# LayerNorm mean in the raw Bass kernel: residual tiles summed on the Vector engine, then two fp32 matmuls instead of sixteen float32r ones

A Trainium2 kernel in raw Bass, reviewed for correctness before it was run.

## The reference

~~~python
import math
import jax
import jax.numpy as jnp
from jax import lax
import numpy as np
D_MODEL = 1024
BATCH = 1
SEQ = 512
DEPTH = 2
N_HEADS = 4
HEAD_DIM = D_MODEL // N_HEADS
BLOCK = 128
D_FF = 2816
N_EXPERTS = 8
TOP_K = 2
D_FF_EXPERT = D_FF // 4
PLE_DIM = 256
N_A = DEPTH // 2
N_B = DEPTH - N_A
N_DENSE = (DEPTH + 1) // 2
N_MOE = DEPTH // 2
DEEPNORM_ALPHA = (2.0 * DEPTH) ** 0.25
DEEPNORM_BETA = (8.0 * DEPTH) ** -0.25
FORGET_BIAS_INIT = 2.0
LN_EPS = 1e-5
kernel_name = "yoco_stickbreak_fox_moe_deepnorm"
def layer_norm(x, g, b):
    xf = x.astype(jnp.float32)
    mu = jnp.mean(xf, axis=-1, keepdims=True)
    var = jnp.mean(jnp.square(xf - mu), axis=-1, keepdims=True)
    y = (xf - mu) * lax.rsqrt(var + LN_EPS) * g.astype(jnp.float32) + b.astype(jnp.float32)
    return y.astype(x.dtype)
def split_heads(t):
    b, s, _ = t.shape
    return t.reshape(b, s, N_HEADS, HEAD_DIM).transpose(0, 2, 1, 3)
def merge_heads(o):
    b, h, s, dh = o.shape
    return o.transpose(0, 2, 1, 3).reshape(b, s, h * dh)
def stick_breaking_attention(q, k, v):
    b, h, s_len, _ = q.shape
    nb = s_len // BLOCK
    scale = 1.0 / math.sqrt(HEAD_DIM)
    r = jnp.arange(BLOCK)
    tri_in = (r[:, None] > r[None, :]).astype(jnp.float32)
    outs = []
    for bi in range(nb):
        lo, hi = bi * BLOCK, (bi + 1) * BLOCK
        nk = bi + 1
        z = jnp.einsum('bhqd,bhkd->bhqk', q[:, :, lo:hi], k[:, :, :hi]).astype(jnp.float32) * scale
        mask = jnp.arange(hi)[None, :] < (lo + r)[:, None]
        log_1m = jnp.where(mask, -jax.nn.softplus(z), 0.0)
        lb = log_1m.reshape(b, h, BLOCK, nk, BLOCK)
        tail_in = jnp.einsum('bhqnj,js->bhqns', lb, tri_in)
        rb = jnp.arange(nk)
        tri_x = (rb[:, None] > rb[None, :]).astype(jnp.float32)
        tail_x = jnp.einsum('bhqm,mn->bhqn', jnp.sum(lb, axis=-1), tri_x)
        tail = (tail_in + tail_x[..., None]).reshape(b, h, BLOCK, hi)
        a = jnp.where(mask, jnp.exp(jax.nn.log_sigmoid(z) + tail), 0.0)
        outs.append(jnp.einsum('bhqk,bhkd->bhqd', a.astype(v.dtype), v[:, :, :hi]))
    return merge_heads(jnp.concatenate(outs, axis=2))
def forgetting_attention(q, k, v, c):
    s_len = q.shape[2]
    nb = s_len // BLOCK
    scale = 1.0 / math.sqrt(HEAD_DIM)
    r = jnp.arange(BLOCK)
    outs = []
    for bi in range(nb):
        lo, hi = bi * BLOCK, (bi + 1) * BLOCK
        z = jnp.einsum('bhqd,bhkd->bhqk', q[:, :, lo:hi], k[:, :, :hi]).astype(jnp.float32) * scale
        z = z + c[:, :, lo:hi, None] - c[:, :, None, :hi]
        mask = jnp.arange(hi)[None, :] <= (lo + r)[:, None]
        w = jax.nn.softmax(jnp.where(mask, z, -jnp.inf), axis=-1)
        outs.append(jnp.einsum('bhqk,bhkd->bhqd', w.astype(v.dtype), v[:, :, :hi]))
    return merge_heads(jnp.concatenate(outs, axis=2))
def swiglu(x, w_gu, w_down):
    g, u = jnp.split(x @ w_gu, 2, axis=-1)
    return (jax.nn.silu(g) * u) @ w_down
def moe_swiglu(x, w_router, w_gu, w_down):
    logits = jnp.einsum('bsd,de->bse', x, w_router).astype(jnp.float32)
    top_val, top_idx = lax.top_k(logits, TOP_K)
    gates = jax.nn.softmax(top_val, axis=-1)
    gate_full = jnp.einsum('bsk,bske->bse', gates,
                           jax.nn.one_hot(top_idx, N_EXPERTS, dtype=jnp.float32))
    gate_full = gate_full.astype(x.dtype)
    out = jnp.zeros_like(x)
    for e in range(N_EXPERTS):
        out = out + gate_full[..., e:e + 1] * swiglu(x, w_gu[e], w_down[e])
    return out
def setup_inputs(seed: int = 0) -> dict:
    key = jax.random.key(seed)
    ks = jax.random.split(key, 20)
    d = D_MODEL
    f32 = jnp.float32
    sd = d ** -0.5
    beta = DEEPNORM_BETA
    nrm = lambda k, shape: jax.random.normal(k, shape, f32)
    x = nrm(ks[0], (BATCH, SEQ, d))
    p = nrm(ks[1], (DEPTH, BATCH, SEQ, PLE_DIM))
    qkv_col_scale = jnp.concatenate([jnp.ones((2 * d,), f32), jnp.full((d,), beta, f32)])
    a_w_qkv = nrm(ks[2], (N_A, d, 3 * d)) * sd * qkv_col_scale
    a_w_o = nrm(ks[3], (N_A, d, d)) * sd * beta
    kvf_col_scale = jnp.concatenate([jnp.ones((d,), f32), jnp.full((d,), beta, f32),
                                     jnp.ones((N_HEADS,), f32)])
    kvf_w = nrm(ks[4], (d, 2 * d + N_HEADS)) * sd * kvf_col_scale
    kvf_b_f = FORGET_BIAS_INIT + 0.1 * nrm(ks[5], (N_HEADS,))
    b_w_q = nrm(ks[6], (N_B, d, d)) * sd
    b_w_o = nrm(ks[7], (N_B, d, d)) * sd * beta
    ffn_w_gu = nrm(ks[8], (N_DENSE, d, 2 * D_FF)) * sd
    ffn_w_down = nrm(ks[9], (N_DENSE, D_FF, d)) * (D_FF ** -0.5) * beta
    moe_w_router = nrm(ks[10], (N_MOE, d, N_EXPERTS)) * sd
    moe_w_gu = nrm(ks[11], (N_MOE, N_EXPERTS, d, 2 * D_FF_EXPERT)) * sd
    moe_w_down = nrm(ks[12], (N_MOE, N_EXPERTS, D_FF_EXPERT, d)) * (D_FF_EXPERT ** -0.5) * beta
    ple_w_proj = nrm(ks[13], (DEPTH, PLE_DIM, d)) * (PLE_DIM ** -0.5) * beta
    ple_w_gate = nrm(ks[14], (DEPTH, d, d)) * sd
    ln_g = 1.0 + 0.02 * nrm(ks[15], (DEPTH, 2, d))
    ln_b = 0.02 * nrm(ks[16], (DEPTH, 2, d))
    return {"x": x, "p": p, "a_w_qkv": a_w_qkv, "a_w_o": a_w_o,
            "kvf_w": kvf_w, "kvf_b_f": kvf_b_f, "b_w_q": b_w_q, "b_w_o": b_w_o,
            "ffn_w_gu": ffn_w_gu, "ffn_w_down": ffn_w_down,
            "moe_w_router": moe_w_router, "moe_w_gu": moe_w_gu, "moe_w_down": moe_w_down,
            "ple_w_proj": ple_w_proj, "ple_w_gate": ple_w_gate,
            "ln_g": ln_g, "ln_b": ln_b}
def reference(x, p, a_w_qkv, a_w_o, kvf_w, kvf_b_f, b_w_q, b_w_o,
              ffn_w_gu, ffn_w_down, moe_w_router, moe_w_gu, moe_w_down,
              ple_w_proj, ple_w_gate, ln_g, ln_b):
    d = D_MODEL
    k_sh = v_sh = c_sh = None
    for i in range(DEPTH):
        if i < N_A:
            q, k, v = jnp.split(x @ a_w_qkv[i], 3, axis=-1)
            mix = stick_breaking_attention(split_heads(q), split_heads(k), split_heads(v))
            mix = mix @ a_w_o[i]
        else:
            if i == N_A:
                kvf = x @ kvf_w
                k_sh = split_heads(kvf[..., :d])
                v_sh = split_heads(kvf[..., d:2 * d])
                log_f = jax.nn.log_sigmoid(kvf[..., 2 * d:].astype(jnp.float32)
                                           + kvf_b_f.astype(jnp.float32))
                c_sh = jnp.cumsum(log_f.transpose(0, 2, 1), axis=-1)
            j = i - N_A
            q = split_heads(x @ b_w_q[j])
            mix = forgetting_attention(q, k_sh, v_sh, c_sh) @ b_w_o[j]
        x = layer_norm(DEEPNORM_ALPHA * x + mix, ln_g[i, 0], ln_b[i, 0])
        if i % 2 == 0:
            ff = swiglu(x, ffn_w_gu[i // 2], ffn_w_down[i // 2])
        else:
            ff = moe_swiglu(x, moe_w_router[i // 2], moe_w_gu[i // 2], moe_w_down[i // 2])
        x = layer_norm(DEEPNORM_ALPHA * x + ff, ln_g[i, 1], ln_b[i, 1])
        x = x + (p[i] @ ple_w_proj[i]) * jax.nn.sigmoid(x @ ple_w_gate[i])
    return x
_drawn_inputs = setup_inputs
def setup_inputs(seed=0):
    import zlib
    import numpy as np
    out = dict(_drawn_inputs(seed))
    spreads = {}
    factors = {'kvf_b_f': 64.0}
    for name, (base, spread) in spreads.items():
        noise = np.random.default_rng([zlib.crc32(name.encode()), seed]).standard_normal(out[name].shape)
        drawn = base * np.exp(spread * noise) if base else spread * noise
        out[name] = jnp.asarray(drawn.astype(out[name].dtype))
    for name, factor in factors.items():
        out[name] = (out[name] * factor).astype(out[name].dtype)
    return out
~~~

## The kernel before

This version passed the check below.

Parts that the change does not touch are left out, as marked.

~~~python
from contextlib import ExitStack
import concourse.bass as bass
from concourse import mybir
F32 = mybir.dt.float32
R32 = mybir.dt.float32r
U32 = mybir.dt.uint32
I32 = mybir.dt.int32
ACT = mybir.ActivationFunctionType
ALU = mybir.AluOpType
AX = mybir.AxisListType
P = 128
SEQ = 512
D = 1024
KD = D // P
TT = SEQ // P
H = 4
DH = D // H
DT = DH // P
FF = 2816
KF = FF // P
NE = 8
FE = 704
FC = (3 * P, FE - 3 * P)
KE = -(-FE // P)
FE_LAST = FE - (KE - 1) * P
PD = 256
KP = PD // P
DEPTH = 2
ALPHA = (2.0 * DEPTH) ** 0.25
SCALE = 1.0 / float(DH) ** 0.5
EPS = 1e-5
NEG = -1e30
BIG = 3e38
RAW = 4
SPLIT = 2
DEEP = 4
CH = 1536
WID = [SEQ - n * P for n in range(TT)]
OFF = [sum(WID[:n]) for n in range(TT)]
TRI = sum(WID)
PHASES = [
# ... lines 42 to 46 left out
BASE, SIZE, COUNT, NEXT_SIZE = {}, {}, {}, {}
# ... lines 48 to 52 left out
CHUNKS = _at
assert all(b % RAW == 0 for b in BASE.values())
PROJ_BANKS = [(0, 2, 6, 4), (0, 2, 0, 2)]
SLOT_TILES = (NE + 1) * TT
# ... lines 57 to 67 left out
SLOTS = 6
# ... lines 69 to 86 left out
EARLY = ("q0", "o0", "gu", "gate0", "q1", "o1")
VALUES = ("v0", "v1")
LAG = 3
GATED = {"gu": 0, "gate0": KF, "gate1": KF + KD}
def ahead_of(name, j, q):
    if name in EARLY and isinstance(q, int) and RAW * q + j < BASE[name] + 2:
        return [j + 2] if j == 0 else []
    return [j + 1]
def quads(eng, name, step, peel=False):
    first, rounds = BASE[name] // RAW, COUNT[name] // RAW
    start = 1 if name in EARLY else 0
# ... lines 98 to 110 left out
def build(nc, x, p, a_w_qkv, a_w_o, kvf_w, kvf_b_f, b_w_q, b_w_o, ffn_w_gu, ffn_w_down,
          moe_w_router, moe_w_gu, moe_w_down, ple_w_proj, ple_w_gate, ln_g, ln_b, out):
    with ExitStack() as ctx:
# ... lines 114 to 122 left out
            place[0] += (n + 31) // 32 * 32
            return t
        def sem(name):
            return ctx.enter_context(nc.semaphore(name))
        x_exact = sb("x_exact", [P, KD, SEQ])
        work0 = place[0]
        x_hi = sb("x_hi", [P, KD, SEQ], R32)
        x_lo = sb("x_lo", [P, KD, SEQ], R32)
        raw = [sb(f"raw{i}", [P, CH]) for i in range(RAW)]
        w_hi = [sb(f"w_hi{i}", [P, CH], R32) for i in range(SPLIT)]
        w_lo = [sb(f"w_lo{i}", [P, CH], R32) for i in range(SPLIT)]
        ring = raw + [at(f"ring{i}", [P, CH], F32, base + 6 * i * 1024) for i in range(SLOTS - RAW)]
        ident = sb("ident", [P, P])
        ones = sb("ones", [P, P])
        mean_f = sb("mean_f", [P, P])
        mean_r = sb("mean_r", [P, P], R32)
        neg_ones = sb("neg_ones", [P, P], R32)
        neg_incl = sb("neg_incl", [P, P], R32)
        cum = sb("cum", [P, P])
        keep = sb("keep", [P, P])
        floor_a = sb("floor_a", [P, P])
        clip_b = sb("clip_b", [P, P])
        ln_rows = sb("ln_rows", [64, P])
        ln_cols = sb("ln_cols", [P, 64])
        w_f = sb("w_f", [P, KD, H])
        w_r = sb("w_r", [P, KD, NE])
        b_f = sb("b_f", [P, H])
        zb = at("zb", [P, TRI], F32, place[0])
        ln_a = at("ln_a", [P, TRI], F32, place[0])
        sp_wide = at("sp_wide", [P, SEQ], F32, place[0] + 4 * TRI)
        g_row = at("g_row", [P, D], F32, place[0])
        p_tok = sb("p_tok", [P, TT, PD])
        f_row = at("f_row", [H, SEQ], F32, place[0])
        b_row = at("b_row", [P, D], F32, place[0])
        h_tmp = [sb(f"h_tmp{i}", [P, SEQ]) for i in range(2)]
        eps = sb("eps", [P, 1])
        head_rows = sb("head_rows", [P, H])
        f_abs = sb("f_abs", [P, TT, H])
        f_pre = sb("f_pre", [P, TT, H])
        neg_max = sb("neg_max", [P, TT])
        row_sum = sb("row_sum", [P, TT])
        row_inv = sb("row_inv", [P, TT])
        logits = sb("logits", [P, TT, NE])
        top = sb("top", [P, TT, NE])
        top_at = sb("top_at", [P, TT, NE], U32)
        top_f = sb("top_f", [P, TT, 2])
        g_diff = sb("g_diff", [P, TT])
        g_exp = sb("g_exp", [P, TT])
        g_sum = sb("g_sum", [P, TT])
        g_one = sb("g_one", [P, TT])
        g_two = sb("g_two", [P, TT])
# ... lines 174 to 183 left out
        G = (place[0] + 63) // 64 * 64
        KB = 1024
# ... lines 186 to 248 left out
        WB = [(m + 1) * P for m in range(TT)]
        OB = [sum(WB[:m]) for m in range(TT)]
        bank = [ctx.enter_context(nc.psum_tensor(f"bank{i}", [P, 512], F32)) for i in range(8)]
        x_dram = nc.dram_tensor("x_dram", (SEQ, D), F32, kind="Internal").ap()
        y_dram = nc.dram_tensor("y_dram", (2 * SEQ + P, D), F32, kind="Internal").ap()
# ... lines 254 to 259 left out
        out_stored = sem("out_stored")
        hi_ready = sem("hi_ready")
        lo_ready = sem("lo_ready")
        chunk_done = sem("chunk_done")
        drained = sem("drained")
        out_hi = sem("out_hi")
        gated = sem("gated")
        hidden = sem("hidden")
        built = sem("built")
        consts = sem("consts")
        turned = sem("turned")
        turned_out = sem("turned_out")
        turned_hi = sem("turned_hi")
        turned_lo = sem("turned_lo")
        summed = sem("summed")
        y_hi_ready = sem("y_hi_ready")
        mean_done = sem("mean_done")
        centred = sem("centred")
        squared = sem("squared")
        var_done = sem("var_done")
        std_ready = sem("std_ready")
        rstd_ready = sem("rstd_ready")
        normed = sem("normed")
        shifted = sem("shifted")
        affine = sem("affine")
        x_ready = sem("x_ready")
        embedded = sem("embedded")
        proj_out = sem("proj_out")
        ple_step = sem("ple_step")
        z_done = sem("z_done")
        absed = sem("absed")
# ... lines 291 to 377 left out
        BUILT = 8
        CONSTS = 2
# ... lines 380 to 496 left out
        def _(pool):
# ... lines 498 to 516 left out
            pool.iota(place_f[:, :, :], pattern=[[SEQ, 2], [P, TT]], base=0, channel_multiplier=1,
                      allow_small_or_imprecise_dtypes=True).then_inc(built, 1)
            pool.wait_ge(mix_lo, 2 * KD)
            pool.iota(lane_ids[:, :], pattern=[[1, P]], base=0, channel_multiplier=0,
                      allow_small_or_imprecise_dtypes=True).then_inc(built, 1)
            pool.iota(tile_ids[:, :], pattern=[[1, SLOT_TILES]], base=0, channel_multiplier=0,
                      allow_small_or_imprecise_dtypes=True).then_inc(built, 1)
            pool.iota(spare[:, :], pattern=[[0, 1]], base=2 * SEQ, channel_multiplier=1,
                      allow_small_or_imprecise_dtypes=True).then_inc(built, 1)
            pool.wait_ge(list_ready, 1)
            pool.wait_ge(rows_stored, 16)
# ... lines 528 to 557 left out
        def _(pe):
# ... lines 559 to 568 left out
            def free_of(value):
                if not isinstance(value, int) or value > 0:
                    pe.wait_ge(drained, value)
            def tiles(name, m_hi, m_lo, ahead=0, slots=SPLIT, arriving=None, between={}, mixed_before=None):
                def step(q, i, j, last):
# ... lines 574 to 612 left out
                        between[4 * i + j]()
                quads(pe, name, step)
            def value_chunk(l, c):
                weights(BASE[VALUES[l]] // RAW + c // RAW, c % RAW)
                if c % 2 == 0 and (l or c):
                    pe.wait_ge(v_ready, 2 * H * l + 2 * (c // 2))
                for t in range(TT):
                    for k in range(4):
                        w, kk = slice(k * 256, (k + 1) * 256), c % 2 * 4 + k
                        mm = mm3(bank[4 + t // 2][:, t % 2 * 256:(t % 2 + 1) * 256], x_hi[:, kk, t * P:(t + 1) * P],
                                 x_lo[:, kk, t * P:(t + 1) * P], w_hi[c % 2][:, w], w_lo[c % 2][:, w],
                                 kk == 0 and t % 2 == 0, kk == KD - 1)
                    if t == 1 and c % 2:
                        mm.then_inc(v_half, 1)
                mm.then_inc(chunk_done, 1)
            def mean(n, k):
                name, per = (("o0", 1), ("down", 2), ("o1", 1))[n]
                pe.wait_ge(drained, DRAINED[name] + per * (k + 1))
                pe.matmul(bank[4][:, :], mean_r[:, :], x_hi[:, k, :], start=k == 0, stop=False)
                mm = pe.matmul(bank[4][:, :], mean_r[:, :], x_lo[:, k, :], start=False, stop=k == KD - 1)
                if k == KD - 1:
                    mm.then_inc(mean_done, 1)
            def variance(n):
                for k in range(KD):
                    pe.wait_ge(squared, KD * n + k + 1)
                    pe.matmul(bank[5][:, :], mean_f[:, :], sq[k % 2][:, :], start=k == 0, stop=k == KD - 1
                              ).then_inc(var_done, 1)
            def turn_p(layer):
                pe.wait_ge(p_loaded, 16 * (layer + 1))
                for k in range(KP):
                    for t in range(TT):
                        mm = pe.transpose(bank[6 + k][:, t * P:(t + 1) * P], p_tok[:, t, k * P:(k + 1) * P], ident[:, :])
                    mm.then_inc(turned, 1)
            def embed(layer):
                pe.wait_ge(turned_lo, KD + KP * (layer + 1))
                name = f"proj{layer}"
                def step(q, i, j, last):
# ... lines 650 to 683 left out
            def scores_a(h):
                for g, n in enumerate(reversed(range(TT))):
                    if h:
                        pe.wait_ge(a_ready, TT * (h - 1) + g + 1)
                    else:
                        pe.wait_ge(drained, DRAINED["k0"] + 4 + g + 1)
                        pe.wait_ge(masks, 1)
                    for d in range(DT):
# ... lines 692 to 694 left out
                    pe.matmul(bank[g][:, 0:P], turn_r[:, :], mask_r[:, :], start=False, stop=True,
                              skip_group_check=True).then_inc(z_done, 1)
            def sp_part(h, n, i):
                return narrow[h][i][:, OFF[n] - SEQ:OFF[n] - SEQ + WID[n]] if n else wide[h][i][:, :]
# ... lines 699 to 718 left out
                    for n in range(TT):
                        if d == 0 and n % 2 == 0:
                            pe.wait_ge(v_ready, 2 * h + n // 2 + 1)
                        mm = mm3(bank[6 + d][:, n * P:], v_hi[:, n, c], v_lo[:, n, c], sp_part(h, n, 0), sp_part(h, n, 1),
                                 n == 0, n == TT - 1)
                mm.then_inc(mixed, DT)
            scores_a(0)
            for h in range(H):
                value_chunk(0, 2 * h)
                tails_a(h)
                value_chunk(0, 2 * h + 1)
                if h + 1 < H:
                    scores_a(h + 1)
                mix_a(h)
            tiles("o0", q_hi, q_lo, mixed_before=0)
            for k in range(KD):
                mean(0, k)
            variance(0)
            tiles("gu", x_hi, x_lo, arriving=0)
            def down_step(q, i, j, last):
                weights(q, j)
                if j % 2 == 0:
                    free_of(DRAINED["down"] + 4 * i + j - 2)
                for k in range(KF // 2):
                    w, kk = slice(k * P, (k + 1) * P), j % 2 * (KF // 2) + k
                    mm = mm3(bank[j // 2][:, :], w_hi[j % 2][:, w], w_lo[j % 2][:, w], h_hi[:, kk, :], h_lo[:, kk, :],
                             kk == 0, kk == KF - 1)
                mm.then_inc(chunk_done, 1)
            pe.wait_ge(drained, DRAINED["down"])
            quads(pe, "down", down_step)
            turn_p(0)
            for k in range(KD):
                mean(1, k)
            variance(1)
            embed(0)
            tiles("gate0", x_hi, x_lo, arriving=KD)
            tiles("q1", x_hi, x_lo, arriving=2 * KD)
            pe.wait_ge(small_loaded, 48)
            pe.wait_ge(embedded, KD)
            for k in range(KD):
                mm = pe.matmul(bank[4][0:H, :], w_f[:, k, :], x_exact[:, k, :], start=k == 0, stop=k == KD - 1)
            mm.then_inc(f_done, 1)
            def turn_f():
                pe.wait_ge(f_step, 1)
                for t in range(TT):
                    mm = pe.transpose(bank[5][:, t * H:(t + 1) * H], f_row[:, t * P:(t + 1) * P], ident[0:H, 0:H])
                mm.then_inc(f_turned, 1)
            def add_gates():
# ... lines 767 to 773 left out
            def scores_b(h):
                pe.wait_ge(sides_ready, h + 1)
                for m in range(TT):
                    if h:
                        pe.wait_ge(wt_ready, TT * (h - 1) + m + 1)
                    else:
                        pe.wait_ge(drained, DRAINED["k1"] + 4 + m + 1)
                    for d in range(DT):
                        f = DT * h + d
# ... lines 783 to 786 left out
                    pe.matmul(bank[m][:, m * P:WB[m]], turn_r[:, :], mask_r[:, :],
                              start=False, stop=True, skip_group_check=True).then_inc(z2_done, 1)
            def turn_b(h):
                for m in range(TT):
# ... lines 791 to 800 left out
                    for n in range(TT):
                        if d == 0 and n % 2 == 0:
                            pe.wait_ge(v_ready, 2 * (H + h) + n // 2 + 1)
                        mm = mm3(bank[6 + d][:, n * P:], v_hi[:, n, c], v_lo[:, n, c], wt[:, n, DT * h, n * P:],
                                 wt[:, n, DT * h + 1, n * P:], n == 0, n == TT - 1)
                mm.then_inc(mixed, DT)
            scores_b(0)
            for h in range(H):
                value_chunk(1, 2 * h)
                turn_b(h)
                value_chunk(1, 2 * h + 1)
                if h + 1 < H:
                    scores_b(h + 1)
                mix_b(h)
            tiles("o1", q_hi, q_lo, mixed_before=KD)
            for k in range(KD):
                mean(2, k)
            variance(2)
            for k in range(KD):
                pe.wait_ge(affine, 2 * KD + k + 1)
                mm = pe.matmul(bank[5][0:NE, :], w_r[:, k, :], x_exact[:, k, :], start=k == 0, stop=k == KD - 1)
            mm.then_inc(router_done, 1)
            def turn_rows(t):
                if t >= 2:
                    pe.wait_ge(rows_copied, t - 1)
                for k in range(KD):
                    mm = pe.transpose(bank[t % 2 * 2 + k // 4][:, k % 4 * P:(k % 4 + 1) * P],
                                      x_exact[:, k, t * P:(t + 1) * P], ident[:, :])
                mm.then_inc(rows_turned, 1)
            pe.wait_ge(route_step, 1)
            for t in range(TT):
                mm = pe.transpose(bank[6][:, t * NE:(t + 1) * NE], logits_e[:, t * P:(t + 1) * P], ident[0:NE, 0:NE])
# ... lines 833 to 856 left out
            pe.wait_ge(tiles_ready, 1)
            pe.wait_ge(drained, DRAINED["turn"])
            def count(e):
                return pe.value_load(tiles_i[0:1, bass.ds(e, 1)], min_val=1, max_val=TT)
# ... lines 861 to 868 left out
            def turn_x(e, count_e):
                def body(n):
                    pe.wait_ge(first_turned, e + 1)
                    pe.nop().then_inc(xg_turned, share(0, n))
                    for t in range(1, n):
                        if t >= 2:
# ... lines 875 to 980 left out
        def _(act):
            def split_hi(q, j, n, last64=None):
# ... lines 983 to 985 left out
                if last64 is None:
                    act.copy(w_hi[j % 2][:, 0:n], raw[j][:, 0:n]).then_inc(hi_ready, 1)
                else:
                    act.wait_ge(last_loaded[j // 2], last64)
                    act.copy(w_hi[j % 2][:, 0:1024], raw[j][:, 0:1024])
                    act.copy(w_hi[j % 2][0:FE_LAST, 1024:1536], raw[j][0:FE_LAST, 1024:1536]).then_inc(hi_ready, 1)
            def second_early(name):
                split_hi(BASE[name] // RAW, 1, SIZE[name])
# ... lines 994 to 997 left out
            def deep_ahead(q, i, j):
                if 4 * i + j + DEEP - 1 < COUNT["gate1"]:
                    c = 4 * q + j + DEEP - 1
                    act.wait_ge(raw_loaded[c % RAW], 16 * (c // RAW + 1))
                    act.wait_ge(chunk_done, c + 1 - DEEP)
                    act.copy(w_hi[c % DEEP][:, 0:SIZE["gate1"]], raw[c % RAW][:, 0:SIZE["gate1"]]).then_inc(hi_ready, 1)
            def tiles_hi(name, dst, scale=1.0, between={}):
                def step(q, i, j, last):
                    ahead(name, q, j, last)
                    act.wait_ge(chunk_done, 4 * q + j + 1)
                    act.activation(dst[:, 4 * i + j, :], bank[j][:, :], ACT.Copy, scale=scale).then_inc(out_hi, 1)
                    if isinstance(i, int) and 4 * i + j in between:
                        between[4 * i + j]()
                quads(act, name, step, peel=True)
            def split_value(l, c):
                c += BASE[VALUES[l]]
                split_hi(c // RAW, c % RAW, KD * P)
            def value_hi(l, g):
                for b in range(2):
                    if b:
                        act.wait_ge(chunk_done, BASE[VALUES[l]] + 2 * g + 2)
                    else:
                        act.wait_ge(v_half, H * l + g + 1)
                    act.copy(v_hi[:, 2 * b:2 * b + 2, g * 256:(g + 1) * 256],
                             bank[4 + b][:, :].rearrange("p (t n) -> p t n", t=2)).then_inc(v_hi_ready, 1)
            def sum_hi(n, k):
                act.wait_ge(summed, KD * n + k + 1)
                act.copy(x_hi[:, k, :], x_exact[:, k, :]).then_inc(y_hi_ready, 1)
            def residual_hi(name, n):
                def step(q, i, j, last):
                    ahead(name, q, j, last)
                    if name != "down":
                        sum_hi(n, 4 * i + j)
                    elif j % 2:
                        sum_hi(n, 2 * i + j // 2)
                quads(act, name, step, peel=True)
            def project_out(j):
                act.wait_ge(chunk_done, BASE["proj0"] + j + 1)
                for s in range(2):
                    op = act.copy(proj[:, 2 * j + s, :], bank[PROJ_BANKS[0][j] + s][:, :])
                op.then_inc(proj_out, 1)
            def affine_tile(n, k):
                g, b = ln_cols[:, n * KD + k:n * KD + k + 1], ln_cols[:, 32 + n * KD + k:33 + n * KD + k]
                act.wait_ge(normed, KD * n + k + 1)
                if n == 2:
                    act.activation(x_exact[:, k, :], x_exact[:, k, :], ACT.Identity, bias=b, scale=g).then_inc(affine, 1)
                else:
                    act.activation(x_hi[:, k, :], x_exact[:, k, :], ACT.Identity, bias=b).then_inc(shifted, 1)
            def shift_exact(k):
                act.activation(x_exact[:, k, :], x_exact[:, k, :], ACT.Identity,
                               bias=ln_cols[:, 32 + k:33 + k]).then_inc(affine, 1)
            def norm(n):
                if n == 1:
                    act.preload_act_table_set("natural_log_exp_and_others")
                for k in range(KD):
                    act.wait_ge(centred, KD * n + k + 1)
                    if k >= 2:
                        act.wait_ge(var_done, KD * n + k - 1)
                    act.activation(sq[k % 2][:, :], x_exact[:, k, :], ACT.Square).then_inc(squared, 1)
                q_proj = BASE["proj0"] // RAW
                if n == 0:
# ... lines 1059 to 1082 left out
            def turned_p(layer):
                for k in range(KP):
                    act.wait_ge(turned, KD + 1 + KP * layer + k + 1)
                    act.copy(pt_hi[layer][:, k, :], bank[6 + k][:, :]).then_inc(turned_hi, 1)
            def gate(layer, n):
                name = f"gate{layer}"
# ... lines 1089 to 1096 left out
                if layer == 0:
                    second_early("q1")
                    for k in range(KD):
                        act.wait_ge(embedded, k + 1)
                        act.copy(x_hi[:, k, :], x_exact[:, k, :]).then_inc(affine, 1)
            for k in range(KD):
                act.wait_ge(turned, k + 1)
                act.copy(x_hi[:, k, :], bank[4 + k % 4][:, :]).then_inc(turned_hi, 1)
                if k in (1, 3):
                    split_hi(0, k // 2, SIZE["q0"])
            tiles_hi("q0", q_hi, SCALE)
            tiles_hi("k0", k_hi)
            def mix_high(l, h):
                act.wait_ge(mixed, KD * l + DT * (h + 1))
                for d in range(DT):
                    act.copy(q_hi[:, DT * h + d, :], bank[6 + d][:, :]).then_inc(mix_hi, 1)
            act.preload_act_table_set("natural_log_exp_and_others")
            for h in range(H):
# ... lines 1115 to 1129 left out
                act.wait_ge(sp_ready, 2 * h + 1)
                act.copy(narrow[h][0][:, :], sp_narrow[h][:, :]).then_inc(sp_hi_ready, 1)
                act.wait_ge(sp_ready, 2 * h + 2)
                act.copy(wide[h][0][:, :], sp_wide[:, :]).then_inc(sp_hi_ready, 1)
                if h:
                    mix_high(0, h - 1)
# ... lines 1136 to 1144 left out
            def gu_step(q, i, j, last):
# ... lines 1146 to 1153 left out
                act.wait_ge(chunk_done, 4 * q + j + 1)
                act.activation(h_tmp[j // 2][:, :], bank[j - 1][:, :], ACT.Silu).then_inc(gated, 1)
                act.wait_ge(hidden, m + 1)
                act.copy(h_hi[:, m, :], h_tmp[j // 2][:, :]).then_inc(out_hi, 2)
            quads(act, "gu", gu_step, peel=True)
            residual_hi("down", 1)
# ... lines 1160 to 1176 left out
            def turned_b(h, m):
                act.wait_ge(w_turned, TT * h + m + 1)
                src = bank[m][:, 0:WB[m]].rearrange("p (n t) -> p n t", t=P)
                act.copy(wt[:, 0:m + 1, DT * h, m * P:(m + 1) * P], src).then_inc(wt_hi_ready, 1)
            for h in range(H):
                if h:
# ... lines 1183 to 1196 left out
            for t in range(TT):
                act.wait_ge(rows_turned, t + 1)
                act.copy(x_rows[:, t, 0:512], bank[t % 2 * 2][:, :])
                act.copy(x_rows[:, t, 512:1024], bank[t % 2 * 2 + 1][:, :]).then_inc(rows_copied, 1)
            act.wait_ge(rows_copied, TT)
            act.dma_start(x_dram.rearrange("(t p) d -> p t d", p=P), x_rows[:, :, :]).then_inc(rows_stored, 16)
# ... lines 1203 to 1265 left out
            deep_hi(0, 2)
            act.nop().then_inc(banks_out, 8)
            act.preload_act_table_set("silu_and_others")
            with experts(nc, act) as e:
# ... lines 1270 to 1273 left out
            def gate_high(c):
# ... lines 1275 to 1278 left out
                else:
                    act.wait_ge(xg_ready, TT * NE + TT)
                act.copy(gate_hi[c][:, 0:n], raw[j][:, 0:n]).then_inc(hi_ready, 1)
            def spread(t):
                act.wait_ge(centre_ready, t + 1)
# ... lines 1284 to 1320 left out
        def _(dve):
            def minus(dst, a, b):
                return dve.tensor_tensor(dst, a, b, ALU.subtract)
            def split_lo(q, j, n, last64=False):
                dve.wait_ge(hi_ready, 4 * q + j + 1)
                if last64:
# ... lines 1327 to 1329 left out
                else:
                    minus(w_lo[j % 2][:, 0:n], raw[j][:, 0:n], w_hi[j % 2][:, 0:n].bitcast(F32)).then_inc(lo_ready, 1)
            def second_early(name):
                split_lo(BASE[name] // RAW, 1, SIZE[name])
# ... lines 1334 to 1346 left out
            def tiles_lo(name, hi, lo, scale=1.0, between={}):
                def step(q, i, j, last):
                    ahead(name, q, j, last)
                    dve.wait_ge(out_hi, OUT_HI[name] + 4 * i + j + 1)
                    low(lo[:, 4 * i + j, :], bank[j][:, :], hi[:, 4 * i + j, :], scale).then_inc(drained, 1)
                    if isinstance(i, int) and 4 * i + j in between:
                        between[4 * i + j]()
                quads(dve, name, step, peel=True)
            def split_value(l, c):
                c += BASE[VALUES[l]]
                split_lo(c // RAW, c % RAW, KD * P)
            def value_lo(l, g):
                c = slice(g * 256, (g + 1) * 256)
                for b in range(2):
                    dve.wait_ge(v_hi_ready, 2 * (H * l + g) + b + 1)
                    low(v_lo[:, 2 * b:2 * b + 2, c], bank[4 + b][:, :].rearrange("p (t n) -> p t n", t=2),
                        v_hi[:, 2 * b:2 * b + 2, c]).then_inc(v_ready, 1)
            def mask(cut):
                dve.tensor_copy(turn_r[:, :], ident[:, :])
                dve.tensor_copy(mask_r[:, :], cut[:, :]).then_inc(masks, 1)
            def sum_exact(k, psum):
                dve.scalar_tensor_tensor(out=x_exact[:, k, :], in0=x_exact[:, k, :], scalar=ALPHA, in1=psum,
                                         op0=ALU.mult, op1=ALU.add).then_inc(summed, 1)
            def sum_low(n, k):
                dve.wait_ge(y_hi_ready, KD * n + k + 1)
                return minus(x_lo[:, k, :], x_exact[:, k, :], x_hi[:, k, :].bitcast(F32))
            def add_residual(n, k, psum):
                sum_exact(k, psum)
                return sum_low(n, k)
            def residual(name, n):
                def step(q, i, j, last):
                    ahead(name, q, j, last)
                    if name != "down":
                        dve.wait_ge(chunk_done, 4 * q + j + 1)
                        add_residual(n, 4 * i + j, bank[j][:, :]).then_inc(drained, 1)
                    elif j % 2:
                        dve.wait_ge(chunk_done, 4 * q + j + 1)
                        dve.wait_ge(affine, KD)
                        add_residual(n, 2 * i + j // 2, bank[j // 2][:, :]).then_inc(drained, 2)
                quads(dve, name, step, peel=True)
            def norm(n):
                dve.wait_ge(mean_done, n + 1)
                for k in range(KD):
                    minus(x_exact[:, k, :], x_exact[:, k, :], bank[4][:, :]).then_inc(centred, 1)
                q_proj = BASE["proj0"] // RAW
                if n == 0:
# ... lines 1393 to 1397 left out
                def scale(k):
                    if n == 2:
                        dve.tensor_tensor(x_exact[:, k, :], x_exact[:, k, :], rstd[:, :], ALU.mult).then_inc(normed, 1)
                    else:
                        dve.scalar_tensor_tensor(out=x_exact[:, k, :], in0=x_exact[:, k, :],
# ... lines 1403 to 1426 left out
            def embed(layer):
                name = f"proj{layer}"
                def step(q, i, j, last):
                    ahead(name, q, j, last)
                    dve.wait_ge(chunk_done, 4 * q + j + 1)
                    for s in range(2):
                        op = dve.tensor_copy(proj_tok[:, 2 * s:2 * s + 2, j * 256:(j + 1) * 256],
                                             bank[j % 2 * 2 + s][:, :].rearrange("p (t n) -> p t n", t=2))
                    op.then_inc(drained, 1)
                quads(dve, name, step)
            def gate(layer):
                name = f"gate{layer}"
                def step(q, i, j, last):
# ... lines 1440 to 1447 left out
                    dve.wait_ge(gated, GATED[name] + k + 1)
                    dve.tensor_tensor(proj[:, k, :], source, sig[:, k, :], ALU.mult).then_inc(drained, 1)
                    dve.wait_ge(drained, DRAINED[name] + k + 1)
                    dve.scalar_tensor_tensor(out=x_exact[:, k, :], in0=x_exact[:, k, :],
                                             scalar=ln_cols[:, 32 + KD + k:33 + KD + k], in1=proj[:, k, :],
                                             op0=ALU.add, op1=ALU.add).then_inc(embedded, 1)
                quads(dve, name, step)
                if layer == 0:
                    second_early("q1")
                    for k in range(KD):
                        dve.wait_ge(affine, KD + k + 1)
                        minus(x_lo[:, k, :], x_exact[:, k, :], x_hi[:, k, :].bitcast(F32)).then_inc(x_ready, 1)
            dve.wait_ge(built, BUILT)
            dve.memset(eps[:, :], EPS)
            dve.tensor_scalar(neg_ones[:, :], ones[:, :], -1.0, None, ALU.mult)
            dve.tensor_copy(mean_r[:, :], mean_f[:, :])
            dve.tensor_copy(neg_incl[:, :], neg_incl_f[:, :]).then_inc(consts, 1)
            for k in range(KD):
                dve.wait_ge(turned_hi, k + 1)
                low(x_lo[:, k, :], bank[4 + k % 4][:, :], x_hi[:, k, :]).then_inc(turned_lo, 1)
                if k == 3:
                    split_lo(0, 1, SIZE["q0"])
                dve.tensor_copy(x_exact[:, k, :], bank[4 + k % 4][:, :]).then_inc(turned_out, 1)
                if k == 0:
                    split_lo(0, 0, SIZE["q0"])
            def copy_ln():
                dve.wait_ge(turned, KD + 1)
                dve.tensor_copy(ln_cols[:, :], bank[4][:, 0:64]).then_inc(consts, 1)
            tiles_lo("q0", q_hi, q_lo, SCALE, between={3: copy_ln})
            mask(floor_a)
            tiles_lo("k0", k_hi, k_lo)
# ... lines 1479 to 1483 left out
            for h in range(H):
# ... lines 1485 to 1494 left out
                for g, (part, full) in enumerate(((narrow[h], sp_narrow[h]), (wide[h], sp_wide))):
                    dve.wait_ge(sp_hi_ready, 2 * h + g + 1)
                    minus(part[1][:, :], full[:, :], part[0][:, :].bitcast(F32)).then_inc(sp_lo_ready, 1)
                if h:
                    mix_low(h - 1)
                for g, (part, lo, hi) in enumerate(((narrow[h], SEQ, TRI), (wide[h], 0, SEQ))):
# ... lines 1501 to 1504 left out
                    dve.wait_ge(a_hi_ready, 2 * h + g + 1)
                    minus(part[1][:, :], ln_a[:, lo:hi], part[0][:, :].bitcast(F32)).then_inc(a_lo_ready, 1)
                split_value(0, 2 * h + 2)
            value_lo(0, H - 1)
# ... lines 1509 to 1512 left out
            def gu_step(q, i, j, last):
# ... lines 1514 to 1519 left out
                dve.wait_ge(out_hi, OUT_HI["gu"] + 2 * (m + 1))
                minus(h_lo[:, m, :], t[:, :], h_hi[:, m, :].bitcast(F32)).then_inc(drained, 2)
            quads(dve, "gu", gu_step, peel=True)
            residual("down", 1)
# ... lines 1524 to 1529 left out
            def gate_sums():
# ... lines 1531 to 1538 left out
                for t in range(TT):
                    dve.tensor_copy(t_side[64:128, t * P:(t + 1) * P], ones[64:128, :])
                dve.nop().then_inc(side_step, 1)
                mask(clip_b)
            def gate_lows():
# ... lines 1544 to 1566 left out
            def max_b(h, m):
                dve.wait_ge(z2_done, TT * h + m + 1)
                dve.tensor_reduce(neg_max[:, m:m + 1], bank[m][:, 0:WB[m]], AX.X, ALU.max, negate=True).then_inc(max_ready, 1)
            def weights_b(h, m):
                s = TT * h + m
# ... lines 1572 to 1607 left out
            dve.wait_ge(route_step, 3)
            minus(g_diff[:, :], top[:, :, 1], top[:, :, 0]).then_inc(route_step, 1)
            for t in range(TT):
                op = dve.max_index(top_at[:, t, :], top[:, t, :], logits[:, t, :])
# ... lines 1612 to 1619 left out
            dve.wait_ge(route_step, 7)
            dve.tensor_tensor(sel_any[:, :, :], sel[:, 0, :, :], sel[:, 1, :, :], ALU.add).then_inc(route_step, 1)
            dve.wait_ge(ranked, 1)
            for t in range(TT):
# ... lines 1624 to 1626 left out
            for b in tiles_f:
                dve.memset(b[:, NE:], 1.0)
            dve.tensor_scalar(tiles_f[0][:, 0:NE], counts, float(P), 1.0, ALU.is_gt, ALU.add).then_inc(slot_step, 1)
            dve.wait_ge(slot_step, 2)
            for c in range(2):
                dve.tensor_tensor(sel[:, c, :, :], sel[:, c, :, :], slot_all[:, :, :], ALU.mult)
            dve.scalar_tensor_tensor(out=tiles_f[1][:, 0:NE], in0=counts, scalar=2.0 * P, in1=tiles_f[0][:, 0:NE],
                                     op0=ALU.is_gt, op1=ALU.add).then_inc(slot_step, 1)
            dve.wait_ge(slot_step, 3)
            for c in range(2):
                dve.tensor_reduce(slot_f[:, c, :], sel[:, c, :, :], AX.X, ALU.add)
            dve.scalar_tensor_tensor(out=tiles_f[0][:, 0:NE], in0=counts, scalar=3.0 * P, in1=tiles_f[1][:, 0:NE],
                                     op0=ALU.is_gt, op1=ALU.add).then_inc(slot_step, 1)
            dve.wait_ge(slot_step, 4)
            dve.tensor_copy(slot_i[:, :, :], slot_f[:, :, :]).then_inc(slots_ready, 1)
# ... lines 1642 to 1650 left out
            dve.scalar_tensor_tensor(out=place_d[:, :, :], in0=place_f[:, :, :], scalar=-2.0 * SEQ, in1=part_f[0][:, :, :],
                                     op0=ALU.add, op1=ALU.subtract).then_inc(split_step, 1)
            dve.wait_ge(split_step, 3)
            dve.wait_ge(built, BUILT + 3)
# ... lines 1655 to 1660 left out
            def read_list():
                dve.wait_ge(list_done, 1)
                dve.tensor_scalar(place_c[:, :], bank[4][:, 0:SLOT_TILES], spare[:, 0:1], None, ALU.add).then_inc(list_step, 1)
                dve.wait_ge(list_step, 1)
                dve.tensor_copy(place_i[:, :], place_c[:, :])
# ... lines 1666 to 1800 left out
_INS = ["x", "p", "a_w_qkv", "a_w_o", "kvf_w", "kvf_b_f", "b_w_q", "b_w_o", "ffn_w_gu", "ffn_w_down",
        "moe_w_router", "moe_w_gu", "moe_w_down", "ple_w_proj", "ple_w_gate", "ln_g", "ln_b"]
def kernel(**inputs):
# ... lines 1804 to 1808 left out
    for name in _INS:
        a = np.ascontiguousarray(inputs[name])
        arrays[name] = a
        args.append(nc.dram_tensor(name, a.shape, mybir.dt.from_np(a.dtype), kind="ExternalInput").ap())
    args.append(nc.dram_tensor("result", (1, SEQ, D), F32, kind="ExternalOutput").ap())
# ... lines 1814 to 1816 left out
~~~

## The change

The mean over the model dimension no longer goes through a hi/lo float32r split of every residual tile. As each residual tile is finished, the Vector engine adds it to a running sum `y_sum`, which borrows `h_tmp[0]`. The Tensor engine then needs one fp32 matmul over that sum and one over the last tile. This removes the ScalarE copies, the `x_lo` subtractions, `mean_r` and fourteen matmuls per norm.

~~~diff
--- before.py
+++ after.py
@@ -134,9 +134,8 @@
         ring = raw + [at(f"ring{i}", [P, CH], F32, base + 6 * i * 1024) for i in range(SLOTS - RAW)]
         ident = sb("ident", [P, P])
         ones = sb("ones", [P, P])
         mean_f = sb("mean_f", [P, P])
-        mean_r = sb("mean_r", [P, P], R32)
         neg_ones = sb("neg_ones", [P, P], R32)
         neg_incl = sb("neg_incl", [P, P], R32)
         cum = sb("cum", [P, P])
         keep = sb("keep", [P, P])
@@ -154,8 +153,9 @@
         p_tok = sb("p_tok", [P, TT, PD])
         f_row = at("f_row", [H, SEQ], F32, place[0])
         b_row = at("b_row", [P, D], F32, place[0])
         h_tmp = [sb(f"h_tmp{i}", [P, SEQ]) for i in range(2)]
+        y_sum = h_tmp[0]
         eps = sb("eps", [P, 1])
         head_rows = sb("head_rows", [P, H])
         f_abs = sb("f_abs", [P, TT, H])
         f_pre = sb("f_pre", [P, TT, H])
@@ -271,9 +271,9 @@
         turned_out = sem("turned_out")
         turned_hi = sem("turned_hi")
         turned_lo = sem("turned_lo")
         summed = sem("summed")
-        y_hi_ready = sem("y_hi_ready")
+        gathered = sem("gathered")
         mean_done = sem("mean_done")
         centred = sem("centred")
         squared = sem("squared")
         var_done = sem("var_done")
@@ -624,15 +624,15 @@
                                  kk == 0 and t % 2 == 0, kk == KD - 1)
                     if t == 1 and c % 2:
                         mm.then_inc(v_half, 1)
                 mm.then_inc(chunk_done, 1)
-            def mean(n, k):
-                name, per = (("o0", 1), ("down", 2), ("o1", 1))[n]
-                pe.wait_ge(drained, DRAINED[name] + per * (k + 1))
-                pe.matmul(bank[4][:, :], mean_r[:, :], x_hi[:, k, :], start=k == 0, stop=False)
-                mm = pe.matmul(bank[4][:, :], mean_r[:, :], x_lo[:, k, :], start=False, stop=k == KD - 1)
-                if k == KD - 1:
-                    mm.then_inc(mean_done, 1)
+            def mean(n):
+                name = ("o0", "down", "o1")[n]
+                pe.wait_ge(drained, DRAINED[name] + COUNT[name] - COUNT[name] // KD)
+                pe.wait_ge(gathered, (KD - 2) * (n + 1))
+                pe.matmul(bank[4][:, :], mean_f[:, :], y_sum[:, :], start=True, stop=False)
+                pe.wait_ge(summed, KD * (n + 1))
+                pe.matmul(bank[4][:, :], mean_f[:, :], x_exact[:, KD - 1, :], start=False, stop=True).then_inc(mean_done, 1)
             def variance(n):
                 for k in range(KD):
                     pe.wait_ge(squared, KD * n + k + 1)
                     pe.matmul(bank[5][:, :], mean_f[:, :], sq[k % 2][:, :], start=k == 0, stop=k == KD - 1
@@ -730,10 +730,9 @@
                 if h + 1 < H:
                     scores_a(h + 1)
                 mix_a(h)
             tiles("o0", q_hi, q_lo, mixed_before=0)
-            for k in range(KD):
-                mean(0, k)
+            mean(0)
             variance(0)
             tiles("gu", x_hi, x_lo, arriving=0)
             def down_step(q, i, j, last):
                 weights(q, j)
@@ -746,10 +745,9 @@
                 mm.then_inc(chunk_done, 1)
             pe.wait_ge(drained, DRAINED["down"])
             quads(pe, "down", down_step)
             turn_p(0)
-            for k in range(KD):
-                mean(1, k)
+            mean(1)
             variance(1)
             embed(0)
             tiles("gate0", x_hi, x_lo, arriving=KD)
             tiles("q1", x_hi, x_lo, arriving=2 * KD)
@@ -812,10 +810,9 @@
                 if h + 1 < H:
                     scores_b(h + 1)
                 mix_b(h)
             tiles("o1", q_hi, q_lo, mixed_before=KD)
-            for k in range(KD):
-                mean(2, k)
+            mean(2)
             variance(2)
             for k in range(KD):
                 pe.wait_ge(affine, 2 * KD + k + 1)
                 mm = pe.matmul(bank[5][0:NE, :], w_r[:, k, :], x_exact[:, k, :], start=k == 0, stop=k == KD - 1)
@@ -1019,18 +1016,11 @@
                     else:
                         act.wait_ge(v_half, H * l + g + 1)
                     act.copy(v_hi[:, 2 * b:2 * b + 2, g * 256:(g + 1) * 256],
                              bank[4 + b][:, :].rearrange("p (t n) -> p t n", t=2)).then_inc(v_hi_ready, 1)
-            def sum_hi(n, k):
-                act.wait_ge(summed, KD * n + k + 1)
-                act.copy(x_hi[:, k, :], x_exact[:, k, :]).then_inc(y_hi_ready, 1)
             def residual_hi(name, n):
                 def step(q, i, j, last):
                     ahead(name, q, j, last)
-                    if name != "down":
-                        sum_hi(n, 4 * i + j)
-                    elif j % 2:
-                        sum_hi(n, 2 * i + j // 2)
                 quads(act, name, step, peel=True)
             def project_out(j):
                 act.wait_ge(chunk_done, BASE["proj0"] + j + 1)
                 for s in range(2):
@@ -1366,14 +1356,17 @@
                 dve.tensor_copy(mask_r[:, :], cut[:, :]).then_inc(masks, 1)
             def sum_exact(k, psum):
                 dve.scalar_tensor_tensor(out=x_exact[:, k, :], in0=x_exact[:, k, :], scalar=ALPHA, in1=psum,
                                          op0=ALU.mult, op1=ALU.add).then_inc(summed, 1)
-            def sum_low(n, k):
-                dve.wait_ge(y_hi_ready, KD * n + k + 1)
-                return minus(x_lo[:, k, :], x_exact[:, k, :], x_hi[:, k, :].bitcast(F32))
             def add_residual(n, k, psum):
                 sum_exact(k, psum)
-                return sum_low(n, k)
+                if not isinstance(k, int) or 0 < k < KD - 1:
+                    dve.wait_ge(summed, KD * n + k + 1)
+                    if not isinstance(k, int) or k > 1:
+                        dve.wait_ge(gathered, (KD - 2) * n + k - 1)
+                    before = x_exact[:, 0, :] if isinstance(k, int) and k == 1 else y_sum[:, :]
+                    dve.tensor_tensor(y_sum[:, :], before, x_exact[:, k, :], ALU.add).then_inc(gathered, 1)
+                return dve.nop()
             def residual(name, n):
                 def step(q, i, j, last):
                     ahead(name, q, j, last)
                     if name != "down":
@@ -1459,9 +1452,8 @@
                         minus(x_lo[:, k, :], x_exact[:, k, :], x_hi[:, k, :].bitcast(F32)).then_inc(x_ready, 1)
             dve.wait_ge(built, BUILT)
             dve.memset(eps[:, :], EPS)
             dve.tensor_scalar(neg_ones[:, :], ones[:, :], -1.0, None, ALU.mult)
-            dve.tensor_copy(mean_r[:, :], mean_f[:, :])
             dve.tensor_copy(neg_incl[:, :], neg_incl_f[:, :]).then_inc(consts, 1)
             for k in range(KD):
                 dve.wait_ge(turned_hi, k + 1)
                 low(x_lo[:, k, :], bank[4 + k % 4][:, :], x_hi[:, k, :]).then_inc(turned_lo, 1)
~~~

## The check

The check is the build for the chip, then a run in the instruction-level simulator with its race detector on. The run must end, and the outputs must be finite and agree with the reference within bounds. The ways it can end:

A. it passes
B. a data race: two accesses to the same memory (SBUF, PSUM or DRAM) that nothing orders, a PSUM bank conflict among them
C. a semaphore race: a wait that different increments can meet, or an increment or clear that is not ordered with a wait and can change what the wait sees
D. deadlock or hang: instructions wait on each other for ever, whether the build finds the cycle, the simulator stops, or the run times out
E. NaN or inf turns up in an output or on the way
F. wrong values: finite, but they differ from the reference by more than the check allows
G. a read of memory that was never written or still holds another tile's data, or an access out of bounds
H. the build refuses the kernel: no space, an operand or instruction that the hardware rules do not allow, or a check of the builder such as low-precision accumulation
I. the chip stops the program with an error

## The review, before the run

**First and last terms of `y_sum` (highest risk).** Static k=0 adds nothing. k=1 reads `x_exact[:, 0, :]` and tile 1, k=2..6 add in place, and k=7 goes straight to PE. That covers eight tiles once each.

A non-integer k always takes the `y_sum` branch, so a looped k must lie in 2..6.
- `o0` and `o1` have two rounds. The first is covered by EARLY and the last by `peel=True`, so every k should be an integer.
- `down` has 16 chunks in four rounds, with k = 2i + j//2. It is not in EARLY, so `start` is 0.
- If the hidden body of `quads` loops from i=0, k=0 would add leftover SwiGLU data. `gathered` would then rise by 7 instead of 6, and PE's wait for 12 would be met before tile 6 is added.
- If round 0 is static, the looped k are 2..5 and the code is right. The three `isinstance` guards fit that reading, but the shown lines do not prove it.

**`gathered` counts.** There are six increments per norm. The wait for tile k is 6n+k-1, exactly the adds already made. PE waits for `(KD - 2) * (n + 1)` = 6, 12, 18. Correct under the static reading.

**`summed`.** Eight increments per norm. The DVE wait 8n+k+1 covers the read after write of `x_exact`, and for k=1 both tiles. PE waits for 8(n+1) before reading tile 7. The norm's in-place subtraction waits for `mean_done`, so it follows both PE reads.

**`drained` on `dve.nop()`.** Under the Trainium skill's PSUM page, a nop's increment does not show that earlier engine work has completed. Each tile was checked with that in mind.
- k=1..6: `dve.wait_ge(summed, ...)` stands before the nop, so the bank read has finished.
- k=0 has no such wait. PE rewrites bank 0 only for chunk 4, whose low split DVE issues in chunk 3's step, after `sum_exact(0)`. Assuming `weights` waits on `lo_ready`, that closes it, in `down` as well.
- k=7: PE itself waits for `summed` 8(n+1) in `mean` before reusing the bank.
- Totals stay 8 per `o0`/`o1` and 16 for `down`. The waits D+7 and D+14 match `COUNT - COUNT // KD`.

**ScalarE without `sum_hi`.** ACT can now run further ahead in `residual_hi`. In the old `down`, the step at j=1 split chunk 2 without any preceding wait on chunk 0. The passing version must therefore already guard `w_hi` reuse inside the split. Safe.

**Aliases of `h_tmp[0]`.** It starts 4096 bytes after `zb`. It overlaps the tail of `zb`/`ln_a`, the first half of `sp_wide`, all of `f_row` and the first half of `b_row`.
- Norm 1: the `gu` reads end behind `out_hi`, then on DVE itself. `f_row` is written long after `mean_done`.
- Norm 2: `turn_f` precedes `o1` on PE. The `b_row` load is hidden. If it waits on the second `turn_p`, it follows `mean(2)`. If it starts once `f_row` is dead, it collides with `y_sum`.

**Bank 4.** Its earlier readers are behind `drained` D+7. The two matmuls use start/stop correctly, with nothing else in the bank between them.

**Shapes and numerics.** Everything is fp32 and, `mean_f` apart, [128,512], all inputs starting at partition 0. `variance` already uses `mean_f` in fp32. The sum order costs only rounding. Removing `mean_r` frees 512 bytes.

**Deadlock.** DVE waits only on its own issued work here, and PE waits only on DVE. No cycle.

The place that deserves the least trust is `add_residual` for a looped k in `down`, followed by the hidden `b_row` load.

A 0.56, B 0.14, C 0.03, D 0.02, E 0.01, F 0.20, G 0.01, H 0.02, I 0.01
Forecast: A.

## The result

The version failed with a data race.

~~~text
RaceCondition: Single-core race (core 0)
READ(h_tmp0_83) without proper synchronization with prior op WRITE(h_tmp0_83) which is DVE instruction #514, but this READ is only synchronized with DVE instructions through #513.
Prior Instruction I-8938 : DVE TensorTensor wait:S[gathered]>=17 out=[dt.float32@h_tmp0_83_set:[[512, 128], [1, 512]]] in=[dt.float32@h_tmp0_83_set:[[512, 128], [1, 512]], dt.float32@x_exact_49_set+3072:[[4096, 128], [1, 512]]] op=AluOpType.add  update:S[gathered]++1
Current Instruction I-4441 :  PE Matmult wait:S[gathered]>=18 out=[dt.float32@bank4_set:[[512, 128], [1, 512]]] in=[dt.float32@h_tmp0_83_set:[[512, 128], [1, 512]], dt.float32@mean_f_64_set:[[128, 128], [1, 128]]] start_tensor_calc=True stop_tensor_calc=False tile_size=(128, 128) tile_position=(0, 0) 
~~~

## The repair

A later version passed the same check. Against the failing version:

~~~diff
--- before.py
+++ after.py
@@ -86,27 +86,27 @@
     _n += COUNT[_name]
 EARLY = ("q0", "o0", "gu", "gate0", "q1", "o1")
 VALUES = ("v0", "v1")
 LAG = 3
 GATED = {"gu": 0, "gate0": KF, "gate1": KF + KD}
 def ahead_of(name, j, q):
     if name in EARLY and isinstance(q, int) and RAW * q + j < BASE[name] + 2:
         return [j + 2] if j == 0 else []
     return [j + 1]
-def quads(eng, name, step, peel=False):
+def quads(eng, name, step, peel=False, unrolled=False):
     first, rounds = BASE[name] // RAW, COUNT[name] // RAW
     start = 1 if name in EARLY else 0
     end = rounds - 1 if peel else rounds
     def straight(i0, i1):
         for i in range(i0, i1):
             for j in range(RAW):
                 step(first + i, i, j, i == rounds - 1 and j == RAW - 1)
-    if end - start > 2:
+    if end - start > 2 and not unrolled:
         straight(0, start)
         with eng.Fori(start, end) as i:
             for j in range(RAW):
                 step(first + i, i, j, False)
         straight(end, rounds)
     else:
         straight(0, rounds)
 def build(nc, x, p, a_w_qkv, a_w_o, kvf_w, kvf_b_f, b_w_q, b_w_o, ffn_w_gu, ffn_w_down,
           moe_w_router, moe_w_gu, moe_w_down, ple_w_proj, ple_w_gate, ln_g, ln_b, out):
@@ -1353,36 +1353,36 @@
                         v_hi[:, 2 * b:2 * b + 2, c]).then_inc(v_ready, 1)
             def mask(cut):
                 dve.tensor_copy(turn_r[:, :], ident[:, :])
                 dve.tensor_copy(mask_r[:, :], cut[:, :]).then_inc(masks, 1)
             def sum_exact(k, psum):
                 dve.scalar_tensor_tensor(out=x_exact[:, k, :], in0=x_exact[:, k, :], scalar=ALPHA, in1=psum,
                                          op0=ALU.mult, op1=ALU.add).then_inc(summed, 1)
             def add_residual(n, k, psum):
                 sum_exact(k, psum)
-                if not isinstance(k, int) or 0 < k < KD - 1:
+                if 0 < k < KD - 1:
                     dve.wait_ge(summed, KD * n + k + 1)
-                    if not isinstance(k, int) or k > 1:
+                    if k > 1:
                         dve.wait_ge(gathered, (KD - 2) * n + k - 1)
-                    before = x_exact[:, 0, :] if isinstance(k, int) and k == 1 else y_sum[:, :]
+                    before = x_exact[:, 0, :] if k == 1 else y_sum[:, :]
                     dve.tensor_tensor(y_sum[:, :], before, x_exact[:, k, :], ALU.add).then_inc(gathered, 1)
                 return dve.nop()
             def residual(name, n):
                 def step(q, i, j, last):
                     ahead(name, q, j, last)
                     if name != "down":
                         dve.wait_ge(chunk_done, 4 * q + j + 1)
                         add_residual(n, 4 * i + j, bank[j][:, :]).then_inc(drained, 1)
                     elif j % 2:
                         dve.wait_ge(chunk_done, 4 * q + j + 1)
                         dve.wait_ge(affine, KD)
                         add_residual(n, 2 * i + j // 2, bank[j // 2][:, :]).then_inc(drained, 2)
-                quads(dve, name, step, peel=True)
+                quads(dve, name, step, peel=True, unrolled=True)
             def norm(n):
                 dve.wait_ge(mean_done, n + 1)
                 for k in range(KD):
                     minus(x_exact[:, k, :], x_exact[:, k, :], bank[4][:, :]).then_inc(centred, 1)
                 q_proj = BASE["proj0"] // RAW
                 if n == 0:
                     second_early("gu")
                 if n == 1:
                     ahead("proj0", q_proj, 0, False)
~~~

## Which parts matter

Each of these was run through the same check:

- only the part of the repair at lines 95 to 95 (from `def quads(eng, name, step, peel=False):`) of the failing version: failed with a data race, as before
- only the part of the repair at lines 1362 to 1366 (from `if not isinstance(k, int) or 0 < k < KD - 1:`) of the failing version: was refused by the build ("ValueError: Cannot take boolean of RuntimeValue at compile time! Try & or | instead /   line 1379, in residual: quads(dve, name, step, peel=True) /   line 107, in quads: step(first + i, i, j, False)")
- the repair without its part at lines 103 to 103 (from `if end - start > 2:`) of the failing version: was refused by the build ("ValueError: Cannot take boolean of RuntimeValue at compile time! Try & or | instead /   line 1379, in residual: quads(dve, name, step, peel=True, unrolled=True) /   line 107, in quads: step(first + i, i, j, False)")
- the repair without its part at lines 1362 to 1366 (from `if not isinstance(k, int) or 0 < k < KD - 1:`) of the failing version: passed the check
- the repair without its part at lines 1379 to 1379 (from `quads(dve, name, step, peel=True)`) of the failing version: was refused by the build ("ValueError: Cannot take boolean of RuntimeValue at compile time! Try & or | instead /   line 1379, in residual: quads(dve, name, step, peel=True) /   line 107, in quads: step(first + i, i, j, False)")

## Why

The fault is a looped tile index that meets guards written for Python integers.

**The loop.** `down` is not in `EARLY`, so `start = 1 if name in EARLY else 0` gives 0. It has 16 chunks in four rounds, and `peel=True` makes `end` 3. The repair's diff shows the test `if end - start > 2`, which 3 - 0 meets, so rounds 0 to 2 run under `eng.Fori(start, end)`. In them `k = 2 * i + j // 2` is a runtime value covering tiles 0 to 5. Only round 3 has integer k, namely 6 and 7. `o0` and `o1` have two rounds and are fully unrolled.

**The count.** `if not isinstance(k, int) or 0 < k < KD - 1:` is true for every runtime k, so tile 0 also adds and increments `gathered`.
- Norm 0 adds six, total 6.
- Norm 1 adds seven, total 13.
- Norm 2 starts at 13. Tiles 1 to 5 bring it to 18 and tile 6 to 19.

**The message.** The prior DVE add waits for 17 = 6·2 + 6 - 1 and reads `x_exact` at offset 3072 = 6·512. It is tile 6 of norm 2. The PE matmul waits for `(KD - 2) * (n + 1)` = 18, which tile 5's add already meets. PE may therefore read `y_sum` while tile 6's add is still writing it. The other wait, on `drained`, is fed by `dve.nop()`, which does not show that the add has finished.

**Why not at norm 1.** There too the wait for 12 is met by tile 5. In `down`, however, tile 6 is added at j = 1, and `ahead_of` places the split of the last chunk in the j = 2 step, after that add. PE probably waits for that split before its last chunk, which orders the add. In `o1`, tile 6 is added at j = 2, after the last chunk's split was issued in the same step. This is read from `ahead_of`; the bodies of `ahead` and `weights` are not printed.

**A second consequence.** In `down`, tile 0 takes `before = y_sum[:, :]`, whatever `h_tmp[0]` last held, which `gu` had used. Norm 1's mean then includes leftover data. No run with the looped add got as far as a comparison of values, so this effect was not observed.

**The repair.** `unrolled=True` on the residual's `quads`, with the test `and not unrolled`, makes every k an integer on DVE. Tile 0 adds nothing, tile 1 starts from `x_exact[:, 0, :]`, and the totals are 6, 12 and 18. This cures both the order and the sum.

The runs decide which parts count. Without the rewritten guards (lines 1362 to 1366) the repair still passed, so they are only a simplification. The new parameter alone (line 95) failed as before. The rewritten guards alone were refused, and so was the full repair without line 103 or without line 1379, because a runtime k reached a Python comparison. That refusal also confirms that k was a runtime value. Lines 95, 103 and 1379 together were enough to pass; no run left out line 95 alone, but the other two use its parameter.

What #513 is cannot be told for certain. It may be tile 6's `sum_exact`, whose `summed` wait precedes the nop.

## On a chip

Yes. By the code, norm 1's mean would include leftover `h_tmp[0]` data on every run, and in norm 2 the Tensor engine could read `y_sum` before tile 6's add has landed. The second point rests also on the Trainium skill's page "PSUM — Partial Sum Buffer", which says that a nop's semaphore increment can fire while earlier engine work is still in flight; nothing was run on a chip.

## The review in hindsight

The review named the cause: "`gathered` would then rise by 7 instead of 6", with leftover SwiGLU data in the sum. It still forecast A.

The step that went wrong is "The three `isinstance` guards fit that reading". A guard that takes the add branch for every runtime k does not show that tile 0 is never looped. The loop body was left out, but `start = 1 if name in EARLY else 0` was shown and the review itself noted that `start` is 0. For `o0` and `o1` it read `start` as the number of static first rounds. The same reading applied to `down` gives no static first round, so any loop there starts at tile 0.

It also did not carry the extra increment forward. A total of 13 after norm 1 makes norm 2's wait for 18 pass one add early. Its `drained` check for tiles 1 to 6 covered only the bank read ("so the bank read has finished"), not the `y_sum` add that sits between the `summed` wait and the nop.

## What to carry to other kernels

When a step function serves both unrolled and looped rounds, work out which indices the loop really covers, and check each special case (first, last) under a runtime index. An `isinstance(k, int)` guard silently sends every looped index down one branch. Carry a cumulative semaphore's surplus into every later phase: one extra increment lets later waits on that semaphore be met one increment early, and the race may be reported in a phase whose own code is right. Do not count an increment on a nop as proof that the engine instruction before it is done, unless the engine has waited for that instruction, or drained, before the nop.
